# A change to a kernel

A Trainium2 kernel in raw Bass. Each change is traced through the code before it is run; then its result is given, and at the end why.

## The inputs

From the reference program:

~~~python
D_MODEL = 2048
BATCH = 1
SEQ = 256
DEPTH = 1
HEAD_DIM = 64
D_MIX = D_MODEL
N_MIX_HEADS = D_MIX // HEAD_DIM
N_CONV_GROUPS = N_MIX_HEADS // 4
N_FOX_HEADS = (N_MIX_HEADS - N_CONV_GROUPS) // 2
N_NSA_HEADS = N_MIX_HEADS - N_CONV_GROUPS - N_FOX_HEADS
NSA_GROUP = 4
N_NSA_KV = N_NSA_HEADS // NSA_GROUP
D_FOX = N_FOX_HEADS * HEAD_DIM
D_NSA = N_NSA_HEADS * HEAD_DIM
D_NSA_KV = N_NSA_KV * HEAD_DIM
D_CONV = N_CONV_GROUPS * HEAD_DIM
IN_SPLITS = (D_FOX, D_FOX, D_FOX, N_FOX_HEADS,
             D_NSA, D_NSA_KV, D_NSA_KV, D_NSA_KV, D_NSA_KV, D_NSA_KV, D_NSA_KV, 3 * N_NSA_HEADS,
             D_CONV, D_CONV)
D_IN = sum(IN_SPLITS)
D_FF = 4 * D_MODEL
Q_BLOCK = 128
CMP_LEN = 32
CMP_STRIDE = 16
SEL_LEN = 64
N_SEL = 16
WINDOW = 512
CONV_WIDTH = 31
N_BUCKETS = 32
MAX_DISTANCE = 128
EPS = 1e-6
NEG = -1e30
BIG = 1e9
kernel_name = "hybrid_fox_nsa_conformer_adaln_trunk"
_drawn_inputs = setup_inputs
def setup_inputs(seed: int = 0) -> dict:
    key = jax.random.key(seed)
    ks = jax.random.split(key, 24)
    n = jax.random.normal
    f32 = jnp.float32
    L, Dh = CMP_LEN, HEAD_DIM
    return {
        "x": n(ks[0], (BATCH, SEQ, D_MODEL), f32),
        "c": n(ks[1], (BATCH, D_MODEL), f32),
        "w_mod": n(ks[2], (DEPTH, D_MODEL, 6 * D_MODEL), f32) * (0.5 * D_MODEL ** -0.5),
        "b_mod": n(ks[3], (DEPTH, 6 * D_MODEL), f32) * 0.02,
        "norm1_g": 1.0 + 0.05 * n(ks[4], (DEPTH, D_MODEL), f32),
        "w_in": n(ks[5], (DEPTH, D_MODEL, D_IN), f32) * D_MODEL ** -0.5,
        "b_f": jax.random.uniform(ks[6], (DEPTH, N_FOX_HEADS), f32, 3.0, 6.0),
        "w_cmp_k": n(ks[7], (DEPTH, L, Dh, Dh), f32) * (L * Dh) ** -0.5,
        "w_cmp_v": n(ks[8], (DEPTH, L, Dh, Dh), f32) * (L * Dh) ** -0.5,
        "pos_cmp": n(ks[9], (DEPTH, L, Dh), f32) * 0.5,
        "conv_w": n(ks[10], (DEPTH, CONV_WIDTH, D_CONV), f32) * CONV_WIDTH ** -0.5,
        "conv_b": n(ks[11], (DEPTH, D_CONV), f32) * 0.02,
        "conv_ln_g": 1.0 + 0.05 * n(ks[12], (DEPTH, D_CONV), f32),
        "conv_ln_b": n(ks[13], (DEPTH, D_CONV), f32) * 0.02,
        "w_out": n(ks[14], (DEPTH, D_MIX, D_MODEL), f32) * D_MIX ** -0.5,
        "norm2_g": 1.0 + 0.05 * n(ks[15], (DEPTH, D_MODEL), f32),
        "w_mlp1": n(ks[16], (DEPTH, D_MODEL, D_FF), f32) * D_MODEL ** -0.5,
        "w_mlp2": n(ks[17], (DEPTH, D_FF, D_MODEL), f32) * D_FF ** -0.5,
        "rel_bias": n(ks[18], (N_BUCKETS, N_NSA_HEADS), f32) * 0.5,
        "final_g": 1.0 + 0.05 * n(ks[19], (D_MODEL,), f32),
    }
def setup_inputs(seed=0):
    import zlib
    import numpy as np
    out = dict(_drawn_inputs(seed))
    spreads = {}
    factors = {'norm1_g': 6.885,
     'b_f': 4.004,
     'conv_b': 29.718,
     'conv_ln_g': 24.863,
     'conv_ln_b': 62.929,
     'rel_bias': 2.702,
     'norm2_g': 4.973,
     'pos_cmp': 3.029}
    for name, (base, spread) in spreads.items():
        noise = np.random.default_rng([zlib.crc32(name.encode()), seed]).standard_normal(out[name].shape)
        drawn = base * np.exp(spread * noise) if base else spread * noise
        out[name] = __import__('jax').numpy.asarray(drawn.astype(out[name].dtype))
    for name, factor in factors.items():
        out[name] = (out[name] * factor).astype(out[name].dtype)
    return out
~~~

## The kernel

This version passes the check below. Parts that the changes do not touch are left out, as marked.

~~~python
import math
from contextlib import ExitStack
import numpy as np
import concourse.bass as bass
from concourse import mybir
P = 128
D = 2048
S = 256
TT = S // P
KT = D // P
FF = 4 * D
HD = 64
NFOX = 12
NNSA = 12
# ... lines 15 to 22 left out
GW = 512
TAIL = 176
NB = 32
NEG = -1e30
SCALE = 8.0
# ... lines 28 to 35 left out
CA, CG, FV, FE, NQ, NS, NC, FA, FB, FC, TL = range(N_IN)
STRAIGHT = (FV, FE, TL)
OPEN_LONG = {FA: 3, FB: 0, FC: 1, TL: 2}
OPEN_LATE = {CA: 3, CG: 0, FV: 1, FE: 2}
UNITS = [(g, 0, 1, g % 4, True, g not in OPEN_LONG) for g in range(N_IN)]
# ... lines 41 to 45 left out
N_UNITS = len(UNITS)
COPIED = [u for u, (g, q, n, _, _, closed) in enumerate(UNITS) if closed and q + n < 4]
ADDED = [u for u, (g, q, n, _, _, closed) in enumerate(UNITS) if closed and q + n == 4]
BEFORE = [max((w for w in range(u) if UNITS[w][3] == UNITS[u][3]), default=None) for u in range(N_UNITS)]
IN_QUARTERS = [(g, q) for g, first, n, *_ in UNITS for q in range(first, first + n)]
N_IN_Q = len(IN_QUARTERS)
FIRST_HALF = [2 * sum(unit[2] for unit in UNITS[:u]) for u in range(N_UNITS + 1)]
# ... lines 53 to 60 stand in the diff
G_OUT = N_IN
G_MLP = G_OUT + 4
N_GROUPS = G_MLP + 8 * QUARTERS
BPAD = 384
ARENA = 68 * 1024 + 512
AT_XN = 47 * 1024 - 512
# ... lines 67 to 73 left out
FOX_STEPS = NFOX + 1
# ... lines 75 to 83 left out
OUT_END = [last_half(i, range(8)) for i in range(4)]
EARLY_END = [last_half(i, range(3)) for i in range(4)]
# ... lines 86 to 96 left out
AHEAD = 3
# ... lines 98 to 120 left out
def pairs(step):
    first, count, t = (0, NFOX, step) if step < FOX_STEPS else (NFOX, 2 * NNSA, step - FOX_STEPS)
    if t % 2:
        return None, first + t - 1, None
    return first + t if t < count else None, None, first + t - 2 if t else None
MOD_FIRST = 8
# ... lines 127 to 145 stand in the diff
assert LATE_SLOTS + sum(LATE_LOADS.values()) == MOD_G2 - MOD_LATE
FIRST_UP = [(i, j) for j in range(4) for i in (0, 1, 3)] + [(2, j) for j in range(4)]
# ... lines 148 to 150 left out
LATE_SCALE = {6: (8, 2, MOD_LATE + 4), 12: (10, 2, MOD_LATE + 8), 18: (12, 2, MOD_LATE + 12), 24: (14, 2, MOD_G2)}
LATE_H = {13: 4, 17: 5, 21: 6, 26: 7}
HW = GW // 2
SPLIT_HALVES = (1, 3, 5)
N_SPLIT = len(SPLIT_HALVES)
SPLIT_QUARTERS = range(1, QUARTERS - 1)
FIRST_SPLIT = (2, 3)
# ... lines 158 to 161 left out
def split_of(q, cg, j):
    first = FIRST_SPLIT[0] if isinstance(q, int) and q == 0 else 0
    return (cg - first) * N_SPLIT + SPLIT_HALVES.index(j)
def split_count(q, cg, j):
    if isinstance(q, int) and q == 0:
        return split_of(0, cg, j) + 1
# ... lines 168 to 174 stand in the diff
          convw_d, convb_d, lng_d, lnb_d, rel_d, onehot_d, out_d):
    f32, f32r = mybir.dt.float32, mybir.dt.float32r
    ALU, ACT, AX = mybir.AluOpType, mybir.ActivationFunctionType, mybir.AxisListType
    bias_scratch = nc.dram_tensor("bias_scratch", (NNSA, BPAD), f32, kind="Internal").ap()
    x2_scratch = nc.dram_tensor("x2_scratch", (P, TT * D), f32, kind="Internal").ap()
    ctx = ExitStack()
    with ctx:
        def sb(name, shape, dt=f32, where=ctx):
            return where.enter_context(nc.sbuf_tensor(name, shape, dt))
        def sem(name):
            return ctx.enter_context(nc.semaphore(name))
        raw = [sb(f"raw{i}", [P, 4 * GW]) for i in range(4)]
# ... lines 187 to 198 left out
        m_sum = sb("m_sum", [P, 4 * KT])
# ... lines 200 to 205 left out
        n1 = sb("n1", [P, KT])
        n2 = sb("n2", [P, KT])
        scale_h = sb("scale_h", [P, KT])
        ssq = sb("ssq", [P, 3, TT, 4])
# ... lines 210 to 223 left out
        rel_t = sb("rel_t", [NB, NNSA])
# ... lines 225 to 235 left out
        def at(name, start, shape, dt=f32):
            return nc.alloc_sbuf_tensor_at(name, shape, dt, offset=arena_at + start)
        def in_hold(name, start, shape, dt=f32):
            return nc.alloc_sbuf_tensor_at(name, shape, dt, offset=hold_at + start)
        K = 1024
        act_both = in_hold("act", 0, [P, KT, 2, S], f32r)
        act_hi, act_lo = act_both[:, :, 0, :], act_both[:, :, 1, :]
# ... lines 243 to 250 left out
        x_a = at("x_a", 0, [P, TT, D])
        sq_a = at("sq_a", 16 * K, [P, D])
        onehot = at("onehot", 24 * K, [NB, S])
        bias_p = at("bias_p", 25 * K, [NNSA, BPAD])
        xn_t = at("xn_t", AT_XN, [P, KT, S])
        h_f = [at(f"h_f{i}", AT_XN + 16 * K + 2 * K * i, [P, 2 * S]) for i in range(2)]
# ... lines 257 to 315 left out
        quad = [ctx.enter_context(nc.psum_tensor(f"quad{i}", [P, 4 * GW], f32)) for i in range(2)]
        pair = [quad[i // 2][:, i % 2 * 2 * GW:(i % 2 + 1) * 2 * GW] for i in range(4)]
        aux = [pair[2 + i // 2][:, i % 2 * GW:(i % 2 + 1) * GW] for i in range(4)]
        head_bank, o_bank, spare = aux[0:2], aux[2], aux[3]
        c_in = sem("c_in")
        col_in = sem("col_in")
        rel_in = sem("rel_in")
        c_ps = sem("c_ps")
        early_full = [sem(f"early_full{i}") for i in range(2)]
        c_row = sem("c_row")
        first_in = [sem(f"first_in{i}") for i in range(MOD_FIRST)]
        small_in = sem("small_in")
        x_in = [sem(f"x_in{i}") for i in range(TT)]
        consts = sem("consts")
        raw_full = [sem(f"raw_full{i}") for i in range(4)]
        mod_full = [sem(f"mod_full{i}") for i in range(2)]
        late_full = [sem(f"late_full{i}") for i in range(4)]
        hi_done = sem("hi_done")
        lo_done = sem("lo_done")
        pe_half = sem("pe_half")
        evac_act = sem("evac_act")
# ... lines 337 to 339 left out
        mod_step = sem("mod_step")
# ... lines 341 to 344 left out
        act_sq = sem("act_sq")
# ... lines 346 to 358 left out
        xn_ok = sem("xn_ok")
# ... lines 360 to 365 left out
        xt_ps = sem("xt_ps")
        xt_ok = sem("xt_ok")
        col_ok = sem("col_ok")
        h_ok = sem("h_ok")
        h_ready = sem("h_ready")
# ... lines 371 to 375 left out
        bias_ps = sem("bias_ps")
        bias_row = sem("bias_row")
# ... lines 378 to 421 left out
        h_hi = sem("h_hi")
# ... lines 423 to 447 left out
        t_step = sem("t_step")
        t_made = sem("t_made")
# ... lines 450 to 455 stand in the diff
            return tensor[(j // 2) % 4][:, (j % 2) * 2 * width:(j % 2 + 1) * 2 * width]
        def results_of(g, bank):
# ... lines 458 to 472 left out
        def mod_buffer(m):
            slot = MOD_SLOT[m]
# ... lines 475 to 477 left out
        def late_buffer(j):
            slot, uses = j % LATE_SLOTS, j // LATE_SLOTS + 1
# ... lines 480 to 492 left out
        def _(sp):
            def weights(g, q):
                sp.wait_ge(lo_done, (g - 1) * 8 + 2 * q + 2)
                sp.dma_start(raw[q][:, :], main_d[g * 4 + q, :, :]).then_inc(raw_full[q], 16)
            def modulation(m, slot):
                sp.wait_ge(mod_step, m)
                sp.dma_start(mod_raw[slot][:, :], wmod_d[m, :, :]).then_inc(mod_full[slot], 16)
            def late_modulation(j):
                if j >= LATE_SLOTS:
                    sp.wait_ge(mod_step, MOD_LATE + j - LATE_SLOTS + 2)
                dst, full, _ = late_buffer(j)
                sp.dma_start(dst[:, :], wmod_d[MOD_LATE + j, :, :]).then_inc(full, 16)
            sp.dma_start(c_col[:, :], c_d).then_inc(c_in, 16)
            def first_modulation(m):
# ... lines 507 to 533 stand in the diff
                         (convb[:, :], convb_d), (lng[:, :], lng_d), (lnb[:, :], lnb_d),
                         (pos_t[:, :], pos_d)]
                assert len(loads) == N_SMALL
# ... lines 537 to 556 stand in the diff
                    m += 1
                if turn == SMALL_TURN:
                    small_loads()
                if turn == X2_TURN:
                    sp.wait_ge(mt_ps, 6)
                    for tt in range(TT):
                        sp.dma_start(x2[:, tt, 0:2 * GW], x_d[tt * P:(tt + 1) * P, 0:2 * GW]).then_inc(x2_in, 16)
                    late_modulation(3)
                if turn == NSA_TURN + 12:
                    sp.wait_ge(pe_half, max(EARLY_END[2:] + [last_half(i, range(3)) for i in range(2)]))
# ... lines 567 to 609 left out
        def _(pool):
# ... lines 611 to 634 left out
            nc.gpsimd.memset(bias_p[:, :], NEG).then_inc(consts, 1)
            def compressed_zeros():
                pool.wait_ge(pe_half, IN_HALVES)
                pool.wait_ge(mt_ps, 3)
                for dst, value in ((k_cmp[:, :, :], 0.0), (v_cmp_t[:, :, :], 0.0), (v_cmp[:, :, :], 0.0),
                                   (s_cmp[:, :, :, :], NEG), (p_cmp[:, :, :, 16:32], 0.0)):
# ... lines 641 to 647 stand in the diff
            def tap_sums():
# ... lines 649 to 671 left out
        def _(act):
# ... lines 673 to 679 left out
            def first_squares(tt):
                act.wait_ge(x_in[tt], 16)
                for cg in range(4):
                    n = 4 * tt + cg
                    A(sq_a[:, n * GW // 2:(n + 1) * GW // 2].bitcast(mybir.dt.bfloat16),
                      x_a[:, tt, cg * GW:(cg + 1) * GW], ACT.Square, accum_out=ssq[:, 0, tt, cg:cg + 1])\
                        .then_inc(act_sq, 1)
            first_squares(0)
            for n in range(2):
# ... lines 689 to 712 stand in the diff
                act.wait_ge(pe_half, g * 8 + j - 3)
                A(w_hi[j % 4][:, HW:4 * HW], block_half(raw, j, GW)[:, HW:4 * HW], ACT.Copy).then_inc(hi_done, 1)
            def combined_hi(q, i, j):
                n = split_of(q, i - 4, j)
                act.wait_ge(t_made, split_count(q, i - 4, j))
                A(t_hi[n % 2][:, :], t_sum[n % 2][:, :], ACT.Copy).then_inc(t_cast, 1)
            def sums_hi(q, i):
                act.wait_ge(s_made, q * N_SPLIT + (i + 1))
# ... lines 721 to 731 stand in the diff
                act.wait_ge(h_ok, 2 * b + 2)
                A(act_hi[:, 2 * b:2 * b + 2, :], h_f[b % 2][:, :].rearrange("p (k t) -> p k t", k=2), ACT.Copy)\
                    .then_inc(h_hi, 1)
# ... lines 735 to 741 stand in the diff
                act.wait_ge(pe_half, UNIT_END[u])
                for dst, src in results_of(UNITS[u][0], pair[UNITS[u][3]]):
                    last = A(dst, src, ACT.Copy)
                last.then_inc(evac_act, 1)
            def conv_products(tap):
                if tap in DMA_TAPS:
# ... lines 748 to 751 left out
                    for ct in range(CT):
                        last = A((conv_q if n else conv_b)[:, ct, :], conv_in[:, ct, tap:tap + S], ACT.Copy,
                                 scale=convw[:, ct, tap:tap + 1])
                    last.then_inc(tap_part, 1)
                if tap in SCALAR_TAPS:
                    i = SCALAR_TAPS.index(tap)
                    act.wait_ge(conv_sem, CHAIN_TAPS.index(SCALAR_TAPS[i - 2]) + 1 if i > 2 else 1)
                    for ct in range(CT):
                        dst = conv_y[:, ct, :] if tap == 0 else conv_p[i % 2][:, ct, :]
# ... lines 761 to 780 stand in the diff
                    last = A(score[a % 2][:, at:at + n], score[a % 2][:, at:at + n], ACT.Exp, scale=-1.0,
                             bias=neg_max[:, 2 * a + tt:2 * a + tt + 1],
                             accum_out=row_sum[:, 2 * a + tt:2 * a + tt + 1])
                last.then_inc(p_ready, 1)
            def copy_transposes(a):
# ... lines 786 to 788 left out
                A(prob_t[a % 2][:, :], head_bank[a % 2][:, 0:3 * P], ACT.Copy).then_inc(t_act, 1)
            def mix_hi(n):
                act.wait_ge(mt_ps, n + 1)
                dst = fox_hi[:, 2 * n:2 * n + 2, :] if n < 3 else nsa_hi[:, 2 * n - 6:2 * n - 4, :]
# ... lines 793 to 796 left out
            def squares(n, cg, sums, junk):
                act.wait_ge(x2_sum, sums)
                for tt in range(TT):
                    A(junk[tt][:, cg * GW:(cg + 1) * GW], x2[:, tt, cg * GW:(cg + 1) * GW], ACT.Square,
                      accum_out=ssq[:, n, tt, cg:cg + 1]).then_inc(act_sq, 1)
            junk = [xn2[:, tt, :] for tt in range(TT)]
            def last_squares(tt):
# ... lines 804 to 807 left out
                cols = slice(3 * GW, 4 * GW)
                A(junk[tt][:, cols], x2[:, tt, cols], ACT.Square, accum_out=ssq[:, 1, tt, 3:4]).then_inc(pass_sq, 1)
                act.wait_ge(dve_ms, 2 + tt)
# ... lines 811 to 817 stand in the diff
                for k in range(2):
                    A(h2_f[0][:, k * S + tt * P:k * S + (tt + 1) * P], aux[0][:, k * S + tt * P:k * S + (tt + 1) * P],
# ... lines 820 to 829 stand in the diff
                            act.wait_ge(bias_out, 16)
                        copy_result(u)
                if turn == TAP_HALF - 1:
# ... lines 833 to 838 stand in the diff
                    weight_hi_in(half)
# ... lines 840 to 929 left out
            def scale_shift2(b, source):
                if b >= 2:
                    act.wait_ge(h2_ready, b - 1)
                for k in (2 * b, 2 * b + 1):
                    A(h2_f[b % 2][:, (k % 2) * S:(k % 2 + 1) * S], source[:, (k % 2) * S:(k % 2 + 1) * S],
                      ACT.Identity, bias=m_sum[:, 2 * KT + 2 * k:2 * KT + 2 * k + 1],
                      scale=scale_h[:, k:k + 1]).then_inc(h_ok, 1)
                if b >= 2:
                    act.wait_ge(h_ok, KT + 2 * b + 2)
                    A(act_hi[:, 2 * b:2 * b + 2, :], h2_f[b % 2][:, :].rearrange("p (k t) -> p k t", k=2), ACT.Copy)\
                        .then_inc(h_hi, 1)
            def normalized(b):
                if b in RAW_B:
# ... lines 943 to 949 stand in the diff
                    act.wait_ge(u_ready, i)
                A(relu[:, :], pair[UP_PAIR[i]][:, :], ACT.Relu).then_inc(up_used, 1)
            def copy_rest(q, i):
                act.wait_ge(u_ready, q * 4 + i)
                banks = quad[i % 2][:, :].rearrange("p (m h t) -> p m h t", m=4, h=2)
                A(relu[:, :].rearrange("p (k t) -> p k t", k=4), banks[:, :, 1, :], ACT.Copy).then_inc(up_copy, 1)
            def cast_up(q, i):
                act.wait_ge(up_square, q * 4 + (i - 3))
                A(u_hi[:, 4 * i:4 * i + 4, :], relu[:, :].rearrange("p (k t) -> p k t", k=4), ACT.Copy)\
                    .then_inc(u_cast, 1)
            normalized(1)
            for n in range(4, 8 * HALVES):
# ... lines 962 to 968 stand in the diff
                    if n == relu_half(i):
                        act.wait_ge(pe_half, G_MLP * 8 + 28 + i + 1)
                        first_relu(i)
                    if n == relu_half(i) + 1 and i < N_SPLIT:
                        act.wait_ge(u_step, 2 * i + 1)
                        A(u_keep[i][:, :], relu[:, GW:2 * GW], ACT.Copy).then_inc(u_kept, 1)
# ... lines 975 to 1030 left out
        def _(pe):
# ... lines 1032 to 1120 left out
            def last_down_group():
                g = N_GROUPS - 1
                for tt in range(TT):
                    for n, j in enumerate(END_ORDER):
                        if tt == 0:
                            pe.wait_ge(u_ready, (QUARTERS - 1) * 4 + (j // 2 + 1))
                            pe.wait_ge(lo_done, g * 8 + (n + 1))
                        weights = (w_hi[j], w_lo[j]) if j < 4 else (end_hi[j - 4], end_lo[j - 4])
                        for kk in range(2):
                            k = 2 * j + kk
                            last = token_rows(3, j, k, kk, u_hi, u_lo, n == kk == 0, n == 7 and kk == 1, tiles=[tt],
                                              weights=weights)
                    last.then_inc(end_tile, 1)
# ... lines 1134 to 1145 stand in the diff
                    begin = opened and j == kk == 0
                    end = closed and j == 2 * nq - 1 and kk == 1
                    if g in STRAIGHT:
                        last = token_rows(at, n, k, kk, act_hi, act_lo, begin, end, TAIL if g == TL else GW)
                    else:
                        last = feature_rows(at, n, k, kk, begin, end)
                last.then_inc(pe_half, 1)
            def split_rows():
                for cg in range(4):
                    cols = slice(cg * GW, (cg + 1) * GW)
                    mm(aux[cg][:, :], ones_r[:, :], acc_hi[:, cols], start=True, stop=False)
                    last = mm(aux[cg][:, :], ones_r[:, :], acc_lo[:, cols], start=False, stop=True)
                last.then_inc(pe_mod, 1)
            pe.wait_ge(pool_c, 2)
            pe.wait_ge(mod_step, 1)
            for k in range(KT):
                one = mm(quad[0][:, k * P:(k + 1) * P], c_act[:, k:k + 1].to_broadcast([P, P]), ident[:, :],
# ... lines 1163 to 1182 stand in the diff
                if i >= 2 and j == 0:
                    pe.wait_ge(evac_add, added((NC, TL)[i - 2]))
                elif i < 2 and j == 0:
                    pe.wait_ge(early_ok, i + 1)
                elif i == 2 and j == 6:
                    pe.wait_ge(t_act, NFOX + 2 * NNSA)
# ... lines 1189 to 1197 left out
                for kk in range(2):
                    begin = kk == 0 and (j == 0 or i >= 2 and j == 6)
                    end = kk == 1 and n + 1 in (OUT_END[i], EARLY_END[i] if i >= 2 else None)
# ... lines 1201 to 1322 left out
            for slot, (half, step) in enumerate(SLOTS):
                if step is not None:
# ... lines 1325 to 1328 left out
                    if scored is not None:
                        scores(scored)
# ... lines 1331 to 1344 stand in the diff
                    pe.wait_ge(f_sb, 1)
                    mix_transposes(0)
                if slot == MIX_SLOTS[1]:
                    pe.wait_ge(mix_ready, 1)
                    mix_transposes(1)
                if slot == MIX_SLOTS[2]:
# ... lines 1351 to 1411 left out
                if slot == NSA_SLOT + 22:
                    pe.wait_ge(gate_row, 4)
                    compressed_outputs(2)
                if slot == MIX_SLOTS[5]:
# ... lines 1416 to 1422 stand in the diff
                    elif half == LAST_OUT:
                        for tt in range(TT):
                            for n in range(LAST_OUT - BY_TILE + 1, LAST_OUT + 1):
                                if tt and n == LAST_OUT:
# ... lines 1427 to 1433 stand in the diff
                elif b == KT // 4 + 1:
                    pe.wait_ge(raw_used, 1)
# ... lines 1436 to 1442 left out
                last.then_inc(xt_ps, 1)
            def first_half():
                pe.wait_ge(first_hi, 2 * TT)
                pe.wait_ge(lo_done, G_MLP * 8 + 1)
                for k in range(2):
                    for m in range(4):
                        out = pair[UP_PAIR[0]][:, m * S:(m + 1) * S]
                        cols = slice(k * GW + m * P, k * GW + (m + 1) * P)
                        mm(out, w_hi[0][:, cols], act_hi[:, k, :], start=k == 0 and m % 2 == 0, stop=False,
                           skip_group_check=True)
# ... lines 1453 to 1518 left out
        def _(dve):
# ... lines 1520 to 1525 left out
                dve.wait_ge(dve_c, chain[0])
            def weight_lo(g, j, width=GW, last=None):
# ... lines 1528 to 1535 stand in the diff
                v.tensor_tensor_reduce(out=src[:, :], in0=src[:, :], in1=acc[0][:, :], scale=1.0, scalar=0.0,
                                       op0=ALU.mult, op1=ALU.add, accum_out=m_col[:, col:col + 1])\
                    .then_inc(mod_step, 1)
            def modulation_row(m, k, gate, src, full, arrivals, first=False):
# ... lines 1540 to 1542 left out
                dve.wait_ge(mod_step, m + 1)
                out = acc[1 - gate][:, :]
                STT(out, src[:, :], c_act[:, bass.ds(k, 1)], out, ALU.mult, ALU.add).then_inc(mod_step, 1)
# ... lines 1546 to 1551 left out
            def scale_shift(first, count, done, gain, at):
                dve.wait_ge(mod_step, done + 1)
                cols = slice(2 * first, 2 * (first + count))
                link(TTn(m_sum[:, cols], m_col[:, cols], b_col[:, cols], ALU.add))
                STT(scale_h[:, at:at + count], view(m_sum[:, cols], [[2, count]], 1), 1.0, gain[:, at:at + count],
                    ALU.add, ALU.mult).then_inc(col_ok, 1)
            def inverse_rms(n):
                dve.wait_ge(act_sq, 4 * TT * (n + 1))
                link(v.tensor_reduce(newton[:, :], ssq[:, n, :, :], AX.X, ALU.add))
                TS(mean_sq[:, :], newton[:, :], 1.0 / D, EPS, ALU.mult, ALU.add).then_inc(dve_ms, 1)
# ... lines 1562 to 1565 left out
                link(TS(newton[:, :], newton[:, :], -0.5, 1.5, ALU.mult, ALU.add))
# ... lines 1567 to 1575 stand in the diff
            def weight_lo_in(n):
# ... lines 1577 to 1605 stand in the diff
                if tap < 0:
# ... lines 1607 to 1609 left out
                elif tap == CONV_W:
# ... lines 1611 to 1613 left out
                elif tap in VECTOR_TAPS:
                    dve.wait_ge(conv_sem, CHAIN_TAPS.index(tap))
# ... lines 1616 to 1761 left out
            def gated(bank3, row, cols, done):
                gate3 = view(row[:, cols], [[0, TT], [1, GW]])
                if done:
                    dve.wait_ge(x2_sum, done)
# ... lines 1766 to 1775 stand in the diff
                if step is not None:
# ... lines 1777 to 2161 left out
def kernel(x, c, w_mod, b_mod, norm1_g, w_in, b_f, w_cmp_k, w_cmp_v, pos_cmp, conv_w, conv_b, conv_ln_g,
# ... lines 2163 to 2184 left out
    w1, w2 = np.asarray(w_mlp1)[0], np.asarray(w_mlp2)[0]
# ... lines 2186 to 2193 stand in the diff
    stream += [first_up.reshape(16, P, 4 * GW)]
    for q in range(QUARTERS):
        down = blocks(w2[q * D:(q + 1) * D]).reshape(4, 4, P, 2, 4, HW)
        for cg in FIRST_SPLIT if q == 0 else range(4) if q in SPLIT_QUARTERS else ():
# ... lines 2198 to 2237 left out
~~~

## The check

Each version is built for the chip and then run in the instruction-level simulator with its race detector on. The run must end, and the outputs must be finite and agree with the reference within bounds. A version can fail by a data race, a semaphore race, a deadlock, NaN or inf, wrong values, a read of memory that it has not written, or a refusal by the build. The simulator fills memory that was never written with NaN and refuses most reads of bytes that still belong to an earlier tile.

## Change 1, to the kernel above

~~~diff
--- before.py
+++ after.py
@@ -53,8 +53,9 @@
 HALF_AT = [(u, j) for u, unit in enumerate(UNITS) for j in range(2 * unit[2])]
 IN_HALVES = 2 * N_IN_Q
 FIRST_GROUPS = 4
-HALF_AT[0:8] = [(n % 4, n // 4) for n in range(8)]
-UNIT_END = [5 + u if u < 4 else FIRST_HALF[u + 1] for u in range(N_UNITS)]
+FIRST_HALVES = 2 * FIRST_GROUPS
+HALF_AT[0:FIRST_HALVES] = [(2 * (n % 2), n // 2) for n in range(FIRST_HALVES)]
+UNIT_END = [FIRST_HALVES - 1 + u // 2 if u < FIRST_GROUPS else FIRST_HALF[u + 1] for u in range(N_UNITS)]
 assert N_IN_Q == 4 * N_IN
 def added(g):
     return 1 + [UNITS[u][0] for u in ADDED].index(g)
@@ -127,19 +128,23 @@
 MOD_G1 = 2 * KT
 MOD_H2 = 3 * KT
 MOD_G2 = 5 * KT
-MODS_AT = {turn: 1 + (turn in (9, 21, 27, 33)) for turn in range(5, 60, 2) if turn != 45}
+MODS_AT = {turn: 1 for turn in (9, 10, 12, 13, 15, 16, 18, 20, 21, 23, 24, 26, 27, 29, 30, 32, 33, 35, 36, 38, 39, 41, 42, 44)}
+MODS_AT |= {turn: 1 for turn in range(47, 60, 2)}
 MODS_AT |= {FOX_AT + AHEAD + t: 1 for t in (1, 3, 5, 6, 7, 9, 11)}
 MODS_AT |= {NSA_TURN + t: 1 for t in (0, 1, 4, 7, 9, 13, 14, 15, 17, 18, 19, 20, 21, 23)}
 MODS_AT |= {NSA_TURN + t: 2 for t in (5, 11)}
 MOD_LATE = 64
-MOD_SLOT = {m: m % 4 for m in range(8, 20)} | {m: (m - 20) % 3 for m in range(20, 28)}
-MOD_SLOT |= {m: m % 2 for m in range(28, MOD_LATE + 2)}
+MOD_SLOT = {m: m % 4 for m in range(8, 24)} | {m: (m - 24) % 3 for m in range(24, 32)}
+MOD_SLOT |= {m: m % 2 for m in range(32, MOD_LATE + 2)}
+SLOT_LAST = {b: max(m for m in MOD_SLOT if MOD_SLOT[m] == slot) for b, slot in ((4, 3), (6, 2))}
 MOD_USES = {m: sum(MOD_SLOT[n] == MOD_SLOT[m] for n in range(MOD_FIRST, m + 1)) for m in MOD_SLOT}
 MOD_NEXT = {m: next((n for n in MOD_SLOT if n > m and MOD_SLOT[n] == MOD_SLOT[m]), None) for m in MOD_SLOT}
 SMALL_TURN = 44
 LATE_AHEAD = 1
 LATE_MODS = (4, 5, 6, 7, 9, 11, 12, 14, 15, 17, 18, 20, 21, 23, 24)
 LATE_SLOTS = 6
+X_SLOT = 9
+X_TURN = X_SLOT + AHEAD
 LATE_LOADS = {3: 2, 4: 1, 5: 1, 7: 1, 9: 1, 11: 1, 12: 1, 14: 1, 15: 1}
 assert MOD_FIRST + sum(MODS_AT.values()) == MOD_LATE
 assert MOD_LATE + LATE_AHEAD + len(LATE_MODS) == MOD_G2
@@ -168,7 +173,7 @@
     return q * 4 * N_SPLIT + (split_of(q, cg, j) + 1 - (4 - len(FIRST_SPLIT)) * N_SPLIT)
 def relu_half(i):
     return 32 + 2 * i
-H_AT = {12: 2, 20: 3, 27: 4, 33: 5, 39: 6, 45: 7}
+H_AT = {15: 2, 22: 3, 34: 4, 36: 5, 43: 6, 46: 7}
 def view(ap, dims, shift=0):
     return bass.AP(ap.tensor, ap.offset + shift, [list(ap.ap[0])] + [list(d) for d in dims])
 def build(nc, x_d, c_d, wmod_d, bcol_d, bmod_d, n1_d, n2_d, fg_d, main_d, tail_d, bf_d, wck_d, wcv_d, pos_d,
@@ -450,6 +455,8 @@
         t_cast = sem("t_cast")
         t_done = sem("t_done")
         N_SMALL = 7
+        def pair_ready(b):
+            return b + 1 + min(b + 1, 2)
         def half_end(q, i, j):
             return (q * 8 + (G_MLP + i)) * 8 + (j + 1)
         def block_half(tensor, j, width):
@@ -507,27 +514,20 @@
                 sp.dma_start(first_raw[m][:, :], wmod_d[m, :, :]).then_inc(first_in[m], 16)
             for tt in range(TT):
                 sp.dma_start(x_a[:, tt, :], x_d[tt * P:(tt + 1) * P, :]).then_inc(x_in[tt], 16)
-                first_modulation(tt)
+            sp.dma_start(rel_t[:, :], rel_d).then_inc(rel_in, 16)
+            sp.dma_start(onehot[:, :], onehot_d).then_inc(rel_in, 16)
             sp.dma_start(n1[:, :], n1_d).then_inc(col_in, 16)
             sp.dma_start(b_col[:, :], bcol_d).then_inc(col_in, 16)
             def early_modulation(m, steps):
                 sp.wait_ge(mod_step, steps)
                 dst, full, _ = mod_buffer(m)
                 sp.dma_start(dst[:, :], wmod_d[m, :, :]).then_inc(full, 16)
-            def first_block(n):
-                sp.dma_start(raw[n][:, :], main_d[n, :, :]).then_inc(raw_full[n], 16)
-            for m in range(2, 4):
-                first_modulation(m)
-            sp.dma_start(rel_t[:, :], rel_d).then_inc(rel_in, 16)
-            sp.dma_start(onehot[:, :], onehot_d).then_inc(rel_in, 16)
-            first_block(0)
-            first_block(1)
-            for m in range(4, 7):
-                first_modulation(m)
-            sp.wait_ge(mod_step, 4)
-            first_modulation(7)
-            first_block(2)
-            first_block(3)
+            for k in range(4):
+                for m in (2 * k, 2 * k + 1):
+                    if m == MOD_FIRST - 1:
+                        sp.wait_ge(mod_step, 4)
+                    first_modulation(m)
+                sp.dma_start(raw[k][:, :], main_d[k, :, :]).then_inc(raw_full[k], 16)
             def small_loads():
                 loads = [(n2[:, :], n2_d),
                          (bf_b[:, :], bf_d.to_broadcast([P, NFOX])), (convw[:, :, :], convw_d),
@@ -537,20 +537,22 @@
                 for dst, src in loads:
                     sp.dma_start(dst, src).then_inc(small_in, 16)
             def next_quarter(r):
-                sp.wait_ge(lo_done, 2 * (r - 4) + 2)
+                sp.wait_ge(pe_half if r < 8 else lo_done, 2 * (r - 4) + 2)
                 g, q = IN_QUARTERS[r] if r < N_IN_Q else (None, None)
                 if g == TL:
                     sp.dma_start(raw[r % 4][:, 0:4 * TAIL], tail_d[q, :, :]).then_inc(raw_full[r % 4], 16)
                 else:
                     sp.dma_start(raw[r % 4][:, :], main_d[r, :, :]).then_inc(raw_full[r % 4], 16)
-            for n in range(2):
-                early_modulation(MOD_FIRST + n, n + 2)
             m = MOD_FIRST
             for turn, (half, _) in enumerate(TURNS):
                 if half is not None and half % 2:
                     next_quarter(half // 2 + 4)
-                if turn in (1, 3):
-                    early_modulation(10 + turn // 2, 8 - turn // 2)
+                if turn == 1:
+                    early_modulation(MOD_FIRST, 2)
+                    early_modulation(MOD_FIRST + 1, 3)
+                if turn == 3:
+                    early_modulation(MOD_FIRST + 2, 8)
+                    early_modulation(MOD_FIRST + 3, 7)
                 for _ in range(MODS_AT.get(turn, 0)):
                     if MOD_NEXT[m] is not None:
                         early_modulation(MOD_NEXT[m], m + 2)
@@ -641,7 +643,7 @@
                     nc.gpsimd.memset(dst, value).then_inc(zeros, 1)
             def shared_zeros():
                 pool.wait_ge(x2_saved, 16)
-                pool.wait_ge(xn_ok, 2 * TT + 1)
+                pool.wait_ge(xn_ok, 4 * TT + 1)
                 pool.wait_ge(xn_act, 1)
                 pool.wait_ge(raw_ps, len(RAW_B))
                 nc.gpsimd.memset(shared[:, :, :], 0.0).then_inc(shared_zero, 1)
@@ -689,24 +691,25 @@
                 act.wait_ge(c_ps, n + 1)
                 cols = slice(n * (D // 2), (n + 1) * (D // 2))
                 A(acc[0][:, cols], quad[0][:, cols], ACT.Copy).then_inc(c_row, 1)
-            first_squares(1)
             act.wait_ge(dve_ms, 1)
             A(root[:, :], mean_sq[:, :], ACT.Sqrt).then_inc(act_root, 1)
-            def scale_x(half):
+            def scale_x(c):
                 act.wait_ge(rstd_ok, 1)
-                cols = slice(half * (D // 2), (half + 1) * (D // 2))
+                cols = slice(c * GW, (c + 1) * GW)
                 for tt in range(TT):
                     A(x_a[:, tt, cols], x_a[:, tt, cols], ACT.Copy, scale=rstd[:, tt:tt + 1]).then_inc(xn_ok, 1)
-            def copy_x(b):
-                act.wait_ge(xt_ps, b + 1)
-                A(xn_t[:, 2 * b:2 * b + 2, :], aux[b % 2][:, :].rearrange("p (k t) -> p k t", k=2),
+            def copy_x(c):
+                act.wait_ge(xt_ps, c + 1)
+                A(xn_t[:, 4 * c:4 * c + 4, :], pair[2 + c % 2][:, :].rearrange("p (k t) -> p k t", k=4),
                   ACT.Copy).then_inc(xt_ok, 1)
             def weight_hi(g, j, width=GW, end=False):
                 act.wait_ge(raw_full[j // 2], (g + 1) * 16)
                 dst = end_hi[j - 4] if end else w_hi[j % 4]
-                if not end and not (isinstance(g, int) and g == 0 and j < 4):
+                if not end:
                     act.wait_ge(pe_half, g * 8 + j - 3)
-                A(dst[:, 0:2 * width], block_half(raw, j, width), ACT.Copy).then_inc(hi_done, 1)
+                first = isinstance(g, int) and g * 8 + j == FIRST_HALVES
+                A(dst[:, 0:2 * width], block_half(raw, j, width), ACT.Copy)\
+                    .then_inc(hi_done, 1 + FIRST_HALVES if first else 1)
             def split_hi(q, i, j):
                 g = q * 8 + (G_MLP + i)
                 act.wait_ge(raw_full[j // 2], (g + 1) * 16)
@@ -721,11 +724,20 @@
                 A(s_hi[i][:, :], s_sum[i][:, :], ACT.Copy).then_inc(s_cast, 1)
             def weight_hi_in(n):
                 weight_hi(n // 8, n % 8, TAIL if n < IN_HALVES and UNITS[HALF_AT[n][0]][0] == TL else GW)
+            def scale_first(k):
+                act.wait_ge(col_ok, k + 1)
+                h = h_f[k // 2][:, (k % 2) * S:(k % 2 + 1) * S]
+                A(h, xn_t[:, k, :], ACT.Identity, bias=m_sum[:, 2 * k:2 * k + 1], scale=scale_h[:, k:k + 1])\
+                    .then_inc(h_ok, 1)
+                act.wait_ge(h_ok, k + 1)
+                A(act_hi[:, k, :], h, ACT.Copy).then_inc(h_hi, 1)
             def scale_shift(b):
-                act.wait_ge(col_ok, b + 1)
-                act.wait_ge(xt_ok, b + 1)
-                if b >= 2:
-                    act.wait_ge(h_ready, b - 1)
+                act.wait_ge(col_ok, pair_ready(b))
+                act.wait_ge(xt_ok, b // 2 + 1)
+                act.wait_ge(h_ready, pair_ready(b - 2))
+                act.wait_ge(pe_half, FIRST_HALVES)
+                if b in SLOT_LAST:
+                    act.wait_ge(mod_step, SLOT_LAST[b] + 2)
                 for k in (2 * b, 2 * b + 1):
                     A(h_f[b % 2][:, (k % 2) * S:(k % 2 + 1) * S], xn_t[:, k, :], ACT.Identity,
                       bias=m_sum[:, 2 * k:2 * k + 1], scale=scale_h[:, k:k + 1]).then_inc(h_ok, 1)
@@ -735,7 +747,7 @@
             def bias_rows():
                 act.wait_ge(consts, 1)
                 act.wait_ge(bias_ps, 1)
-                A(bias_p[:, P - 1:P - 1 + S], aux[3][0:NNSA, 0:S], ACT.Copy, scale=SCALE).then_inc(bias_row, 1)
+                A(bias_p[:, P - 1:P - 1 + S], quad[0][0:NNSA, 0:S], ACT.Copy, scale=SCALE).then_inc(bias_row, 1)
                 act.wait_ge(bias_row, 1)
                 act.dma_start(bias_scratch[:, :], bias_p[:, :]).then_inc(bias_out, 16)
             def copy_result(u):
@@ -761,20 +773,17 @@
                         last = A(dst, conv_in[:, ct, tap:tap + S], ACT.Copy if tap else ACT.Identity,
                                  scale=convw[:, ct, tap:tap + 1], bias=0.0 if tap else convb[:, ct:ct + 1])
                     last.then_inc(conv_tap, 1)
+            bias_rows()
             scale_x(0)
+            scale_x(1)
             copy_x(0)
             copy_x(1)
-            weight_hi_in(0)
-            scale_shift(0)
-            weight_hi_in(1)
-            weight_hi_in(2)
-            copy_x(2)
-            copy_x(3)
-            scale_x(1)
-            weight_hi_in(3)
-            for b in range(4, KT // 2):
-                copy_x(b)
-            bias_rows()
+            act.wait_ge(xt_ok, 1)
+            scale_first(0)
+            scale_x(2)
+            scale_x(3)
+            for k in range(1, 4):
+                scale_first(k)
             def exp_scores(a):
                 act.wait_ge(s_biased, a + 1)
                 for tt, (at, n) in enumerate(((0, P), (P, S))):
@@ -811,7 +820,7 @@
                 A(root[:, tt:tt + 1], mean_sq[:, tt:tt + 1], ACT.Sqrt).then_inc(act_root, 1)
             def first_rows(tt):
                 act.wait_ge(b0_ps, tt + 1)
-                act.wait_ge(col_ok, KT // 2 + 1)
+                act.wait_ge(col_ok, KT // 2 + 2 + 1)
                 for k in range(2):
                     A(act_hi[:, k, tt * P:(tt + 1) * P], aux[0][:, k * S + tt * P:k * S + (tt + 1) * P], ACT.Identity,
                       bias=m_sum[:, 2 * KT + 2 * k:2 * KT + 2 * k + 1], scale=scale_h[:, k:k + 1]).then_inc(first_hi, 1)
@@ -820,10 +829,8 @@
                       ACT.Identity, bias=m_sum[:, 2 * KT + 2 * k:2 * KT + 2 * k + 1], scale=scale_h[:, k:k + 1])\
                         .then_inc(h_ok if tt else first_hf, 1)
             for turn, (half, step) in enumerate(TURNS):
-                if turn < FIRST_GROUPS:
+                if turn < FIRST_HALVES:
                     continue
-                if turn == FIRST_GROUPS + 1:
-                    scale_shift(1)
                 for u in COPIED:
                     if turn == UNIT_END[u] + 3:
                         if u == COPIED[0]:
@@ -833,6 +840,9 @@
                     act.wait_ge(small_in, 16 * N_SMALL)
                     act.wait_ge(evac_add, added(CG))
                     A(conv_y[:, :, :], conv_y[:, :, :], ACT.Sigmoid).then_inc(conv_sig, 1)
+                if turn == X_TURN:
+                    copy_x(2)
+                    copy_x(3)
                 if turn in H_AT:
                     scale_shift(H_AT[turn])
                 if half is not None:
@@ -943,7 +953,7 @@
                     act.wait_ge(raw_used, b)
                     scale_shift2(b, x_r[b])
                 else:
-                    act.wait_ge(xt_ps, KT // 2 + b - KT // 4 + 1)
+                    act.wait_ge(xt_ps, KT // 4 + b - KT // 4 + 1)
                     A(late_tile(b), aux[b % 2][:, :], ACT.Copy).then_inc(late_ok, 1)
             def first_relu(i):
                 if i:
@@ -962,7 +972,7 @@
                 if 4 <= n < 10:
                     normalized(n - 2)
                 if n in LATE_H:
-                    act.wait_ge(col_ok, KT // 2 + LATE_H[n] - 2)
+                    act.wait_ge(col_ok, KT // 2 + 2 + LATE_H[n] - 2)
                     act.wait_ge(late_ok, LATE_H[n] - KT // 4 + 1)
                     scale_shift2(LATE_H[n], late_tile(LATE_H[n]))
                 for i in range(4):
@@ -1134,12 +1144,14 @@
             def half_in(n):
                 u, j = HALF_AT[n]
                 g, q0, nq, at, opened, closed = UNITS[u]
+                if j == 0 and u in (6, 7):
+                    pe.wait_ge(xt_ok, u - 3)
                 if j == 0 and opened and BEFORE[u] is not None:
                     if BEFORE[u] in COPIED:
                         pe.wait_ge(evac_act, COPIED.index(BEFORE[u]) + 1)
                     else:
                         pe.wait_ge(evac_add, ADDED.index(BEFORE[u]) + 1)
-                pe.wait_ge(h_ready, 2 * q0 + j + 1)
+                pe.wait_ge(h_ready, pair_ready(2 * q0 + j))
                 pe.wait_ge(lo_done, n + 1)
                 for kk in range(2):
                     k = 4 * q0 + 2 * j + kk
@@ -1163,20 +1175,44 @@
                          start=True, stop=True)
                 if k % (KT // 2) == KT // 2 - 1:
                     one.then_inc(c_ps, 1)
-            def x_transposes(b):
-                pe.wait_ge(xn_ok, TT if b < KT // 4 else 2 * TT)
-                if b >= 2:
-                    pe.wait_ge(xt_ok, b - 1)
-                for kk in range(2):
+            def x_transposes(c):
+                pe.wait_ge(xn_ok, TT * (c + 1))
+                if c >= 2:
+                    pe.wait_ge(evac_act, COPIED.index(c) + 1)
+                for kk in range(4):
                     for tt in range(TT):
-                        k = 2 * b + kk
-                        last = nc.tensor.transpose(aux[b % 2][:, kk * S + tt * P:kk * S + (tt + 1) * P],
+                        k = 4 * c + kk
+                        last = nc.tensor.transpose(pair[2 + c % 2][:, kk * S + tt * P:kk * S + (tt + 1) * P],
                                                    x_a[:, tt, k * P:(k + 1) * P], ident[:, :])
                 last.then_inc(xt_ps, 1)
+            def first_sweep(n):
+                k = n // 2
+                pe.wait_ge(raw_full[k], 16)
+                pe.wait_ge(h_ok, k + 1)
+                if n == 0:
+                    pe.wait_ge(bias_row, 1)
+                if n == 1:
+                    pe.wait_ge(xt_ok, 2)
+                h = h_f[k // 2][:, (k % 2) * S:(k % 2 + 1) * S]
+                half = block_half(raw, n, GW)
+                for i in range(2):
+                    g = 2 * (n % 2) + i
+                    weights = half[:, i * GW:(i + 1) * GW]
+                    if g in STRAIGHT:
+                        for tt in range(TT):
+                            last = mm(pair[g][:, tt * GW:(tt + 1) * GW], h[:, tt * P:(tt + 1) * P], weights,
+                                      start=k == 0, stop=k == 3, skip_group_check=True)
+                    else:
+                        for m in range(4):
+                            last = mm(pair[g][:, m * S:(m + 1) * S], weights[:, m * P:(m + 1) * P], h,
+                                      start=k == 0 and m % 2 == 0, stop=k == 3, skip_group_check=True)
+                last.then_inc(pe_half, 1)
             pe.wait_ge(consts, 1)
             pe.wait_ge(c_row, 2)
-            for b in range(KT // 4):
-                x_transposes(b)
+            pe.wait_ge(rel_in, 2 * 16)
+            mm(quad[0][0:NNSA, 0:S], rel_t[:, :], onehot[:, :], start=True, stop=True).then_inc(bias_ps, 1)
+            for c in range(2):
+                x_transposes(c)
             def half_out(n, tiles=range(TT)):
                 i, j = OUT_ITEMS[n - IN_HALVES]
                 at = EARLY_PAIR[i] if i >= 2 and j < 3 else OUT_PAIR[i]
@@ -1331,14 +1367,9 @@
                     if transposed is not None:
                         transposes(transposed)
                         transposes(transposed + 1)
-                if slot == 2:
-                    for b in range(KT // 4, KT // 2):
-                        x_transposes(b)
-                    pe.wait_ge(rel_in, 2 * 16)
-                    mm(spare[0:NNSA, 0:S], rel_t[:, :], onehot[:, :], start=True, stop=True).then_inc(bias_ps, 1)
-                    pe.wait_ge(xt_ok, KT // 2)
-                if slot == 3:
-                    pe.wait_ge(bias_row, 1)
+                if slot == X_SLOT:
+                    for c in range(2, 4):
+                        x_transposes(c)
                 if slot == F_SLOT:
                     forget_sums()
                 if slot == MIX_SLOTS[0]:
@@ -1416,7 +1447,9 @@
                     pe.wait_ge(mix_mul, 6)
                     mix_transposes(5)
                 if half is not None:
-                    if half < IN_HALVES:
+                    if half < FIRST_HALVES:
+                        first_sweep(half)
+                    elif half < IN_HALVES:
                         half_in(half)
                     elif half <= LAST_OUT - BY_TILE:
                         half_out(half)
@@ -1427,7 +1460,7 @@
                                     first_transposes(0)
                                 half_out(n, [tt])
             def normalized(b):
-                pe.wait_ge(xn_ok, 2 * TT + 1)
+                pe.wait_ge(xn_ok, 4 * TT + 1)
                 pe.wait_ge(xn_act, 1)
                 if b == KT // 4:
                     pe.wait_ge(h_ok, KT + 2)
@@ -1528,8 +1561,9 @@
                 dve.wait_ge(hi_done, g * 8 + ((j if last is None else last) + 1))
                 end = last is not None and j >= 4
                 hi, lo = (end_hi[j - 4], end_lo[j - 4]) if end else (w_hi[j % 4], w_lo[j % 4])
+                first = isinstance(g, int) and g * 8 + j == FIRST_HALVES
                 TTn(lo[:, 0:2 * width], block_half(raw, j, width), hi[:, 0:2 * width].bitcast(f32), ALU.subtract)\
-                    .then_inc(lo_done, 1)
+                    .then_inc(lo_done, 1 + FIRST_HALVES if first else 1)
             def modulation_column(m, src, full, arrivals):
                 dve.wait_ge(full, arrivals)
                 col = m if m < MOD_G1 else m - KT
@@ -1567,9 +1601,12 @@
                 TTn(rstd[:, :], rstd[:, :], newton[:, :], ALU.mult).then_inc(rstd_ok, 1)
             dve.wait_ge(c_sig, 1)
             TTn(c_act[:, :], c_tmp[:, :], c_col[:, :], ALU.mult).then_inc(mod_step, 1)
-            dve.wait_ge(c_row, 2)
+            def split_first(k):
+                dve.wait_ge(h_hi, k + 1)
+                TTn(act_lo[:, k, :], h_f[k // 2][:, (k % 2) * S:(k % 2 + 1) * S], act_hi[:, k, :].bitcast(f32),
+                    ALU.subtract).then_inc(h_ready, 1)
             def split_h(b):
-                dve.wait_ge(h_hi, b + 1)
+                dve.wait_ge(h_hi, pair_ready(b))
                 src = h_f[b % 2][:, :].rearrange("p (k t) -> p k t", k=2)
                 TTn(act_lo[:, 2 * b:2 * b + 2, :], src, act_hi[:, 2 * b:2 * b + 2, :].bitcast(f32),
                     ALU.subtract).then_inc(h_ready, 1)
@@ -1577,29 +1614,29 @@
                 weight_lo(n // 8, n % 8, TAIL if n < IN_HALVES and UNITS[HALF_AT[n][0]][0] == TL else GW)
             def first_modulation(m):
                 modulation_column(m, first_raw[m], first_in[m], 16)
-            first_modulation(0)
-            first_modulation(1)
+            dve.wait_ge(x_in[1], 16)
+            for cg in range(4):
+                x_part = x_a[:, 1, cg * GW:(cg + 1) * GW]
+                junk = sq_a[:, (4 + cg) * GW // 2:(5 + cg) * GW // 2].bitcast(mybir.dt.bfloat16)
+                v.tensor_tensor_reduce(out=junk, in0=x_part, in1=x_part, scale=1.0, scalar=0.0, op0=ALU.mult, op1=ALU.add, accum_out=ssq[:, 0, 1, cg:cg + 1])\
+                    .then_inc(act_sq, 1)
             inverse_rms(0)
-            first_modulation(2)
-            first_modulation(3)
-            dve.wait_ge(col_in, 2 * 16)
-            scale_shift(0, 2, 4, n1, 0)
-            weight_lo_in(0)
-            split_h(0)
-            weight_lo_in(1)
-            weight_lo_in(2)
-            first_modulation(4)
-            weight_lo_in(3)
-            for m in range(5, MOD_FIRST):
-                first_modulation(m)
-            scale_shift(2, 2, MOD_FIRST, n1, 2)
+            dve.wait_ge(c_row, 2)
+            for k in range(4):
+                first_modulation(2 * k)
+                first_modulation(2 * k + 1)
+                if k == 0:
+                    dve.wait_ge(col_in, 2 * 16)
+                scale_shift(k, 1, 2 * k + 2, n1, k)
+            for k in range(4):
+                split_first(k)
             def split_h2(b):
                 dve.wait_ge(h_ok, KT + 2 * b + 2)
                 src = h2_f[b % 2][:, :].rearrange("p (k t) -> p k t", k=2)
                 if b < 2:
                     link(v.tensor_copy(act_hi[:, 2 * b:2 * b + 2, :], src))
                 else:
-                    dve.wait_ge(h_hi, KT // 2 + b - 1)
+                    dve.wait_ge(h_hi, KT // 2 + 2 + b - 1)
                 TTn(act_lo[:, 2 * b:2 * b + 2, :], src, act_hi[:, 2 * b:2 * b + 2, :].bitcast(f32),
                     ALU.subtract).then_inc(h2_ready, 1)
             def add_tap(tap):
@@ -1766,10 +1803,8 @@
                 TTn(upd3, bank3, gate3, ALU.mult).then_inc(evac_dve, 1)
             m = MOD_FIRST
             for turn, (half, step) in enumerate(TURNS):
-                if turn < FIRST_GROUPS:
+                if turn < FIRST_HALVES:
                     continue
-                if turn == FIRST_GROUPS + 1:
-                    split_h(1)
                 if turn == 8:
                     dve.wait_ge(bias_out, 16)
                     link(v.memset(conv_in[:, :, 0:CONV_W - 1], 0.0))
@@ -2186,8 +2221,7 @@
     w_o = blocks(np.asarray(w_out)[0]).reshape(16, P, 2, 2 * GW).transpose(0, 2, 1, 3).reshape(32, P, 2 * GW)
     w_o = w_o[[8 * i + j for i, j in OUT_ITEMS]].reshape(16, 2, P, 2 * GW).transpose(0, 2, 1, 3).reshape(16, P, 4 * GW)
     w_i = np.stack([quarters[g][q] for g, q in IN_QUARTERS])
-    w_i[:4] = w_i[:4].reshape(4, P, 2, 2 * GW).transpose(2, 0, 1, 3).reshape(4, 2, P, 2 * GW).transpose(0, 2, 1, 3)\
-        .reshape(4, P, 4 * GW)
+    w_i[:4] = w_i[:4].reshape(4, P, 4, GW).transpose(2, 1, 0, 3).reshape(4, P, 4 * GW)
     stream = [w_i, w_o]
     first_up = blocks(w1[:, :D]).reshape(16, P, 2, 2 * GW).transpose(0, 2, 1, 3).reshape(32, P, 2 * GW)
     first_up = first_up[[8 * i + j for i, j in FIRST_UP]].reshape(16, 2, P, 2 * GW).transpose(0, 2, 1, 3)
~~~

### Trace

1. Hunks in order.
- HALF_AT and UNIT_END: the first eight halves alternate units 0 and 2, and ends become 7, 7, 8, 8.
- MODS_AT, MOD_SLOT, SLOT_LAST, X_SLOT, H_AT: new turns for modulation loads and h pairs.
- `pair_ready`: count map for h_ready, h_hi and col_ok.
- SP: load order; next_quarter r<8 waits on pe_half.
- Pool and `normalized`: xn_ok end becomes 4*TT+1.
- ACT: scale_x in four chunks, copy_x in four-tile chunks, scale_first, bias_rows moved first, hi_done jumps by 9.
- PE: x_transposes in `pair[2..3]`, bias matmul in quad[0], first_sweep reading raw and h_f directly.
- DVE: squares of tile 1, four single-column scale_shifts, split_first, lo_done jumps by 9.
- Host: w_i[:4] reordered.

2. Host layout. `w_i[:4].reshape(4, P, 4, GW).transpose(2, 1, 0, 3)` turns (group, P, k, GW) into (k, P, group, GW). In first_sweep n=5: k=2, half = raw[2] columns 1024..2047, groups 2 and 3. `g = 2 * (n % 2) + i` gives 2, 3. It agrees. Groups 2 and 3 are FV and FE, the straight ones; 0 and 1 take feature rows.

3. PSUM flags. For a feature group, pair[g] has two banks with m=0,1 and m=2,3; start is set at k=0 for m=0 and m=2 only. The Trainium skill's PSUM page says first_mm clears the whole bank's bits, so m=1 and m=3 then overwrite at k=0 and accumulate later. For straight groups each tt owns a bank. All are correct, and stop falls at k=3. Operands are fp32 on both sides, as for the `c_act`/`ident` and `rel_t`/`onehot` matmuls.

4. PSUM reuse. The bias matmul writes quad[0] after `pe.wait_ge(c_row, 2)`, so ACT's reads have ended. first_sweep(0) writes pairs 0 and 1 after `bias_row` 1; first_sweep(1) writes pairs 2 and 3 after xt_ok 2. Later, x_transposes(2) writes pair 2 after evac_act 3 and x_transposes(3) writes pair 3 after evac_act 4. COPIED starts with units 0..3 (closed, q+n=1), so these counts mean units 2 and 3 have been copied. Unit 6 (pair 2) waits xt_ok 3 and unit 7 (pair 3) xt_ok 4. Closed.

5. Does slot 9 deadlock? PE stops before half 9 for evac_act 4, given by ACT at turn UNIT_END+3 = 11. ACT before that does weight_hi_in(8..10), needing pe_half 5, 6, 7, and copy_result(2) needs 8. All are first-sweep counts, already issued. Half 8 needs evac_act 1, given at turn 10. copy_x(2) runs at turn 12 before weight_hi_in(12), whose wait is pe_half 9. The ring moves.

6. Weight counts. Half 8: `hi_done` rises 0 to 9, DVE waits 9, lo_done becomes 9, PE waits n+1 = 9. next_quarter(4) waits pe_half 2, r=7 waits 8, r=8 waits lo_done 10, which is half 9 done. raw[0] is not overwritten before sweeps 0 and 1 have read it. No increment can be mistaken, since no printed wait lies below 9 on hi_done. The skill's overview lists compute semaphores as stepping by 1; whether the builder rejects 9 is not stated there, and this stays a small risk.

7. h counts. scale_first gives h_ok 1..4, then scale_shift(2) gives 5, 6 and waits 2b+2 = 6. h_hi and h_ready: four singles, then pairs 2..7, total 10. pair_ready: 0→2, 1→4, 2→5, 7→10. scale_shift(2) rewrites h_f[0] after h_ready 2 and pe_half 8, so both DVE and PE have read it. split_h2 uses KT//2+2+b-1, and first_rows and LATE_H are shifted by 2 as well. xt_ps totals 4, and `KT // 4 + b - KT // 4 + 1` follows. xn_ok totals 8, plus the late ones.

8. Modulation. Turns 9, 10, 12, 13 carry m = 8..11, so col_ok 5 precedes turn 15. Pair 3 (m≤15) is ready after turn 20, used at 22. Pair 4 after 26, used at 34; pair 5 after 32, at 36; pair 6 after 38, at 43; pair 7 after 44, at 46. The sum is 24+7+7+14+4 = 56 if the keys stay distinct, and 8+56 = 64 meets the assertion. SLOT_LAST: slot 3 ends at m=23, wait 25; slot 2 ends at m=29, wait 31. DVE reaches them at turns 32 and 41, before ACT's 34 and 43.

9. Could pairs 4 and 5 come too late for PE? ACT at turn 36 has passed weight_hi_in(35), which needs halves 0..31 finished. Units after 10 stand on lines 41 to 45, left out. Halves 22.. are quarter 1 for the long groups; if late groups follow with quarter 1, pair 4 is first needed near half 38, and the turns fit. The earlier pair 7 at 45 would not fit a schedule that reaches quarter 3 at half 38, so such a schedule is excluded.

10. Squares. DVE writes sq_a from column 1024 on, ACT below it: disjoint. act_sq wait 8 needs all eight increments, so the mixed engines are harmless. The junk output is bf16 while accum_out is fp32, both tensor inputs start in the same partition, so the quadrant hazard is absent. Whether the builder objects to the bf16 junk is not shown.

11. bias_rows moved ahead of scale_x. Before, bias_out followed every copy_x on ACT's queue, so `dve.wait_ge(bias_out, 16)` at turn 8 and ACT's wait before copy_result of unit 0 also implied x_a was consumed. Now x_a columns 1024..2047 are read at slot 9, after copies of units 0..3. Does conv_in or a copied result lie on x_a (arena bytes 0..16K)? Those allocations, lines 257 to 315 and results_of, are left out. The explicit wait concerns bias_p at 25K. Unsettled.

12. Similar question for act_hi k=0: scale_first(0) needs only col_ok 1 (m≤1), where scale_shift(0) needed m≤3. If first_raw[2] or [3] lay on the first 8K of hold, DVE would still read it. The aliasing lines are left out; SLOT_LAST shows slots 3 and 2 fitting pairs 4-5 and 6-7, while first_raw's places are not printed.

13. SP order: m=7 waits mod_step 4, needing m=2, loaded two rounds earlier. early_modulation(10, 8) then (11, 7) come after sweeps and depend only on first columns. No cycle.

14. Weighing: every printed count, bank and slot closes. The riskiest new access is PE's late read of x_a at slot 9, ordered on PSUM by evac_act 3 and 4 but resting on an unseen layout; a fault there could be a data race. The direct raw read is closed by `sp.wait_ge(pe_half if r < 8 else lo_done, ...)`. Forecast: it passes, with the data race as the main alternative.

Verdict before the run: it passes the check (chance of passing: 64 in 100).

### Result

The version passed the check. It also gave the right result on a Trainium2 chip.

## Why change 1 passed

A near version failed with a data race:

~~~text
RaceCondition: Single-core race (core 0)
WRITE(sq_a_59) without proper synchronization with prior op WRITE(sq_a_59) which is DVE instruction #2, but this WRITE is only synchronized with DVE instructions through #0.
Prior Instruction I-9779 : DVE TENSOR_TENSOR_REDUCE wait:S[x_in1]>=16 out=[dt.float32@sq_a_59_set+1024:[[2048, 128], [1, 512]], dt.float32@ssq_set+4:[[24, 128], [1, 1]]] in=[dt.float32@x_a_58_set+2048:[[4096, 128], [1, 512]], dt.float32@x_a_58_set+2048:[[4096, 128], [1, 512]], 0, 1] isa_opcode=174 verify=True op_name=TENSOR_TENSOR_REDUCE rd1_en=True subdim=0 shape=CustomDveShape.TTSS imm2=0.0 row=1 perf_max=0 stateful=False 
[cut]
~~~

From that version to this one:

~~~diff
--- before.py
+++ after.py
@@ -644,5 +644,5 @@
             def shared_zeros():
                 pool.wait_ge(x2_saved, 16)
-                pool.wait_ge(xn_ok, 2 * TT + 1)
+                pool.wait_ge(xn_ok, 4 * TT + 1)
                 pool.wait_ge(xn_act, 1)
                 pool.wait_ge(raw_ps, len(RAW_B))
@@ -954,5 +954,5 @@
                     scale_shift2(b, x_r[b])
                 else:
-                    act.wait_ge(xt_ps, KT // 2 + b - KT // 4 + 1)
+                    act.wait_ge(xt_ps, KT // 4 + b - KT // 4 + 1)
                     A(late_tile(b), aux[b % 2][:, :], ACT.Copy).then_inc(late_ok, 1)
             def first_relu(i):
@@ -1461,5 +1461,5 @@
                                 half_out(n, [tt])
             def normalized(b):
-                pe.wait_ge(xn_ok, 2 * TT + 1)
+                pe.wait_ge(xn_ok, 4 * TT + 1)
                 pe.wait_ge(xn_act, 1)
                 if b == KT // 4:
@@ -1618,6 +1618,6 @@
             for cg in range(4):
                 x_part = x_a[:, 1, cg * GW:(cg + 1) * GW]
-                v.tensor_tensor_reduce(out=sq_a[:, (2 + cg % 2) * GW:(3 + cg % 2) * GW], in0=x_part, in1=x_part, scale=1.0,
-                                       scalar=0.0, op0=ALU.mult, op1=ALU.add, accum_out=ssq[:, 0, 1, cg:cg + 1])\
+                junk = sq_a[:, (4 + cg) * GW // 2:(5 + cg) * GW // 2].bitcast(mybir.dt.bfloat16)
+                v.tensor_tensor_reduce(out=junk, in0=x_part, in1=x_part, scale=1.0, scalar=0.0, op0=ALU.mult, op1=ALU.add, accum_out=ssq[:, 0, 1, cg:cg + 1])\
                     .then_inc(act_sq, 1)
             inverse_rms(0)
~~~

The easiest place to break was the scratch output of the four new DVE squares of token tile 1, which issue back to back with no wait between them. Now `junk = sq_a[:, (4 + cg) * GW // 2:(5 + cg) * GW // 2]` gives each its own 256 fp32 columns: 1024–1279, 1280–1535, 1536–1791 and 1792–2047. ACT's `first_squares(0)` keeps to 0–1023. No two outputs meet, so no order is needed.

The near version wrote `sq_a[:, (2 + cg % 2) * GW:(3 + cg % 2) * GW]`, so cg=0 and cg=2 both wrote 1024–1535. The message names the prior write, at `sq_a_59_set+1024` with `ssq_set+4`, which is tt=1, cg=0. The later write is cut off, likely cg=2. Its words "only synchronized with DVE instructions through #0" give the deciding rule: issue order on the DVE does not order two writes to the same bytes. Casting the junk to bf16 makes four slots fit the half of `sq_a` left to the DVE.

The same step also changed the `xt_ps` wait. With `KT // 2` it would ask for at least 9 at b=4, while the four early transposes and the four of b=4 to 7 give only 8 in all: a hang. It also raised the `xn_ok` waits from 5 to 9, against the 8 early increments.

The trace in hindsight. The forecast was right. Step 10 came closest: it found DVE and ACT "disjoint" but never compared the four DVE outputs with each other, the very clash that failed in the near version. So the main risk was only half closed.

Step 11 is false in "after copies of units 0..3": columns 1024..1535 wait only for evac_act 3, that is units 0..2; columns 1536..2047 wait for 4.

Step 9 rests on a guess at left-out UNITS lines, and excludes a schedule by assuming that the passing kernel fits it. Steps 11 and 12 rest on left-out allocations, so step 14's "every printed count, bank and slot closes" leaves them aside. The pass leaves no reported fault in the bf16 junk, the increment of 9 or those overlaps.

To carry over. When several unsynchronized DVE instructions are added with throwaway outputs, compute each output's byte range and compare them with each other as well as with the other engine's. A result that nothing reads still counts as a write to the race detector.
